# A change to a kernel

A Trainium2 kernel in Tile for eight cores. Each change is traced through the code before it is run; then its result is given, and at the end why.

## The inputs

From the reference program:

~~~python
D_MODEL = 1024
BATCH = 1
SEQ = 512
DEPTH = 1
HEAD_DIM = 64
D_PLE = 256
A_WIDTH = D_MODEL // 2
A_HEADS = A_WIDTH // HEAD_DIM
MOBA_BLOCK = 256
MOBA_TOPK = 3
Q_BLOCK = 128
REL_BUCKETS = 32
REL_MAX_DIST = 128
B_WIDTH = D_MODEL // 4
POOL_WINDOWS = (2, 4, 8, 16)
B_GROUPS = len(POOL_WINDOWS)
B_GROUP = B_WIDTH // B_GROUPS
C_WIDTH = D_MODEL // 4
C_HEADS = C_WIDTH // HEAD_DIM
SGU_CHUNK = 128
D_MIX = A_WIDTH + B_WIDTH + C_WIDTH
IN_WIDTHS = (A_WIDTH,) * 4 + (B_WIDTH,) * 2 + (C_WIDTH,) * 3
D_IN = sum(IN_WIDTHS)
EPS = 1e-6
NEG = -1e30
kernel_name = "hybrid_moba_pool_sgu_trunk"
_drawn_inputs = setup_float32
def setup_float32(seed: int = 0) -> dict:
    key = jax.random.key(0)
    ks = jax.random.split(key, 14)
    f32 = jnp.float32
    T = SGU_CHUNK
    return {
        'x': jax.random.normal(ks[0], (BATCH, SEQ, D_MODEL), f32),
        'p': jax.random.normal(ks[1], (DEPTH, BATCH, SEQ, D_PLE), f32),
        'norm_g': 1.0 + 0.1 * jax.random.normal(ks[2], (DEPTH, D_MODEL), f32),
        'w_in': jax.random.normal(ks[3], (DEPTH, D_MODEL, D_IN), f32) * D_MODEL ** -0.5,
        'w_out': jax.random.normal(ks[4], (DEPTH, D_MIX, D_MODEL), f32) * D_MIX ** -0.5,
        'rel_bias': 0.5 * jax.random.normal(ks[5], (REL_BUCKETS, A_HEADS), f32),
        'pool_w': jax.random.normal(ks[6], (DEPTH, B_GROUPS, B_GROUP, B_GROUP), f32) * B_GROUP ** -0.5,
        'pool_scale': 1.0 + 0.1 * jax.random.normal(ks[7], (DEPTH, B_WIDTH), f32),
        'sgu_w': jax.random.normal(ks[8], (DEPTH, C_HEADS, T, T), f32) * T ** -0.5,
        'sgu_b': 1.0 + 0.1 * jax.random.normal(ks[9], (DEPTH, C_HEADS, T), f32),
        'ple_w': jax.random.normal(ks[10], (DEPTH, D_PLE, D_MODEL), f32) * D_PLE ** -0.5,
        'ple_gate_w': jax.random.normal(ks[11], (DEPTH, D_MODEL, D_MODEL), f32) * D_MODEL ** -0.5,
        'final_g': 1.0 + 0.1 * jax.random.normal(ks[12], (D_MODEL,), f32),
    }
def setup_float32(seed=0):
    import zlib
    import numpy as np
    out = dict(_drawn_inputs(seed))
    spreads = {}
    factors = {}
    for name, (base, spread) in spreads.items():
        noise = np.random.default_rng([zlib.crc32(name.encode()), seed]).standard_normal(out[name].shape)
        drawn = base * np.exp(spread * noise) if base else spread * noise
        out[name] = __import__('jax').numpy.asarray(drawn.astype(out[name].dtype))
    for name, factor in factors.items():
        out[name] = (out[name] * factor).astype(out[name].dtype)
    return out
def setup_inputs():
    return {k: jnp.asarray(v).astype(jnp.bfloat16) for k, v in setup_float32(0).items()}
~~~

## The kernel

This version passes the check below. Lines that stand in the diff are not repeated here, as marked.

~~~python
import math
# ... lines 2 to 7 stand in the diff
OP = mybir.AluOpType
AX = mybir.AxisListType
GROUPS = [list(range(8))]
CORES = ("core_a", "core_b", "hbm")
NEG = -1.0e30
EPS = 1e-6
# ... lines 14 to 21 stand in the diff
    return np.ascontiguousarray(np.asarray(a, np.float32).astype(ml_dtypes.bfloat16))
def _bucket(n):
    n = np.asarray(n)
    nf = np.maximum(n, 1).astype(np.float32)
    large = 16 + (np.log(nf / np.float32(16)) / np.float32(math.log(8.0)) * np.float32(16)).astype(np.int32)
    return np.where(n < 16, n, np.minimum(large, 31))
def _constants():
    ident = np.eye(128, dtype=np.float32)
    oh = np.zeros((32, 256), np.float32)
    oh[_bucket(255 - np.arange(256)), np.arange(256)] += 1.0
    oh[31] -= 1.0
    band = np.zeros((4, 128, 384), np.float32)
    s, t = np.arange(128)[:, None], np.arange(128)[None, :]
    for i, w in enumerate(WINDOWS):
        inside = (t - s >= 0) & (t - s < w)
# ... lines 37 to 172 stand in the diff
        R = T("R", [128, 8, 64], F32)
        with tc.collective(replica_groups=GROUPS, shared_outs=[R[:]], sems=1) as cc:
            (sem,) = cc.sems
# ... lines 176 to 242 stand in the diff
            nc.vector.bn_aggr(mv[:, i, :], BST[:, :, 6 * i : 6 * i + 6])
        vare = T("vare", [128, 4], F32)
        nc.vector.tensor_scalar(vare[:], mv[:, :, 1], EPS, None, op0=OP.add)
        rstd = T("rstd", [128, 4], F32)
# ... lines 247 to 356 stand in the diff
~~~

## The check

Each version is built for the chip and then run in the instruction-level simulator with its race detector on. The run must end, and the outputs must be finite and agree with the reference within bounds. A version can fail by a data race, a semaphore race, a deadlock, NaN or inf, wrong values, a read of memory that it has not written, or a refusal by the build. The simulator fills memory that was never written with NaN and refuses most reads of bytes that still belong to an earlier tile. Tile gives a tile its slot at its first write; tiles of one tag take their slots in the order in which the code first writes them, while other ready work may be reordered; a deadlock over slots is found when the kernel is built.

## Change 1, to the kernel above

~~~diff
--- before.py
+++ after.py
@@ -2,6 +2,7 @@
 import numpy as np
 import concourse.bass as bass
 from concourse import mybir
+from concourse.libnrt import PhysicalAddress, get_dma_mask_from_physical, logical_to_physical_core_id
 BF = mybir.dt.bfloat16
 F32 = mybir.dt.float32
 ACT = mybir.ActivationFunctionType
@@ -14,8 +15,12 @@
 WINDOWS = (2, 4, 8, 16)
 def input_shard_spec():
     return {
-        "p": (None, None, CORES, None),
+        "p": (None, None, ("core_a", "core_b"), None),
         "rel_bias": (None, CORES),
+        "w_out": (None, None, "hbm"),
+        "ple_w": (None, None, "hbm"),
+        "ple_gate_w": (None, None, "hbm"),
+        "final_g": ("hbm",),
     }
 def _bf16(a):
     import ml_dtypes
@@ -37,136 +42,144 @@
         band[i, :, 0:128] = inside / np.minimum(t + 1.0, w) - (s == t)
         band[i, :, 128:256] = inside / w - (s == t)
         band[i, :, 256:384] = (t + 128 - s < w) / w
-    pair = (s % 64 == t % 64).astype(np.float32)
     tril = (t >= s).astype(np.float32)
-    return ident, oh, band, pair, tril
+    return ident, oh, band, tril
+def _route(arm, rank):
+    me = int(arm) % 128
+    phys = logical_to_physical_core_id(arm.logical - arm.logical % 8 + rank)
+    mask = 0xFFFF if phys == me else get_dma_mask_from_physical(me, phys)
+    return phys % 8, PhysicalAddress.from_phys(phys).rid, mask, bin(mask).count("1")
+def _arrivals(arm, dst):
+    base = arm.logical - arm.logical % 8
+    to = logical_to_physical_core_id(base + dst)
+    total = 0
+    for r in range(8):
+        frm = logical_to_physical_core_id(base + r)
+        total += 16 if frm == to else bin(get_dma_mask_from_physical(frm, to)).count("1")
+    return total
 def kernel(tc, ins, outs):
     nc = tc.nc
-    ident_np, oh_np, band_np, pair_np, tril_np = _constants()
+    ident_np, oh_np, band_np, tril_np = _constants()
     cb_d = nc.inline_tensor(_bf16(np.concatenate([ident_np, tril_np, ident_np[::-1]], 1)), name="c_bf")
     oh_d = nc.inline_tensor(_bf16(oh_np), name="c_oh")
     band_d = nc.inline_tensor(_bf16(band_np.reshape(4 * 128, 384)), name="c_band")
-    pair_d = nc.inline_tensor(np.ascontiguousarray(np.concatenate([pair_np, ident_np], 1)), name="c_pair")
     out = outs[0]
     x, w_in = ins["x"], ins["w_in"]
     pid = nc.sync.partition_id()
+    E = mybir.EngineType
     from contextlib import ExitStack
     with ExitStack() as st:
         sb = st.enter_context(tc.sbuf_pool(name="sb", bufs=1))
         ps = st.enter_context(tc.psum_pool(name="ps", bufs=1))
+        st.enter_context(tc.manual_schedule(engines={E.PE, E.Activation, E.DVE, E.SP}))
         def T(name, shape, dt=BF):
             return sb.tile(shape, dt, name=name)
-        bank_n = [0]
-        def bank(name, tag, shape, dt=F32, bufs=2):
+        def bank(name, tag, shape, dt=F32, bufs=1):
             return ps.tile(shape, dt, name=name, tag=tag, bufs=bufs)
         cb = T("cb", [128, 384])
         ident, tril, flip = cb[:, 0:128], cb[:, 128:256], cb[:, 256:384]
-        gT = T("gT", [128, 8])
+        rows = T("rows", [9, 128])
+        xo = T("xo", [64, 1024])
         xt = T("xt", [128, 4, 1024])
-        xo = T("xo", [128, 512])
-        W = T("W", [128, 8, 512])
+        Wqk = T("Wqk", [128, 8, 128])
+        Wv = T("Wv", [128, 8, 96])
+        Wx = T("Wx", [128, 8, 128])
+        Wg = T("Wg", [128, 8, 128])
         relb = T("relb", [32, 1])
         oh = T("oh", [32, 256])
-        pf = T("pf", [128, 256], F32)
-        pairm, identf = pf[:, 0:128], pf[:, 128:256]
         band = T("band", [128, 384])
         wp = T("wp", [64, 32])
-        psc = T("psc", [128, 1])
-        wsT = T("wsT", [128, 128])
         ws = T("ws", [128, 128])
         bs = T("bs", [1, 128])
-        po = T("po", [64, 256])
-        wo = T("wo", [128, 8, 1024])
-        wg = T("wg", [128, 8, 1024])
-        wple = T("wple", [128, 2, 1024])
+        po = T("po", [128, 256])
+        xr = T("xr", [128, 512])
+        wo = T("wo", [128, 8, 512])
+        wg = T("wg", [128, 8, 512])
+        wple = T("wple", [128, 2, 512])
         fg = T("fg", [128, 512])
-        def wview(off, width):
-            return w_in[0, :, bass.ds(off, width)].rearrange("(k p) c -> p k c", p=128)
+        Bf = T("Bf", [128, 512])
+        grow = T("grow", [1, 384])
+        OB = T("OB", [128, 8, 512])
+        SQ = T("SQ", [128, 8], F32)
+        wv4 = w_in[0, :, 0:2048].rearrange("(k p) (b c) -> p k b c", p=128, b=4)
+        w32 = w_in[0, :, 2304:3328].rearrange("(k p) (b c) -> p k b c", p=128, b=4)
+        wpl = w_in[0, :, 2048:2304].rearrange("(k p) c -> p k c", p=128)
+        xq = x[0].rearrange("(i p) c -> p i c", p=128)
+        def load_x(q):
+            nc.sync.dma_start(out=xt[:, :, q * 256 : (q + 1) * 256], in_=xq[:, :, q * 256 : (q + 1) * 256])
+        def load_qk(a, b):
+            for j in range(2):
+                nc.sync.dma_start(out=Wqk[:, a:b, 64 * j : 64 * j + 64], in_=wv4[:, a:b, j, bass.ds(pid * 64, 64)])
         nc.scalar.dma_start(out=cb[:], in_=cb_d[:, :])
-        nc.scalar.dma_start(out=pf[:], in_=pair_d[:, :])
-        for q in range(4):
-            nc.sync.dma_start(
-                out=xt[:, :, q * 256 : (q + 1) * 256],
-                in_=x[0, :, q * 256 : (q + 1) * 256].rearrange("(i p) c -> p i c", p=128),
-            )
-            if q == 0:
-                for h in range(2):
-                    nc.sync.dma_start(out=xo[64 * h : 64 * h + 64, :], in_=x[0, bass.ds(pid * 64, 64), 512 * h : 512 * h + 512])
-        with nc.allow_non_contiguous_dma(reason="per-channel scales"):
-            nc.gpsimd.dma_start(out=gT[:], in_=ins["norm_g"][0].rearrange("(k p) -> p k", p=128))
-            nc.sync.dma_start(out=psc[64:96, :], in_=ins["pool_scale"][0, bass.ds(pid * 32, 32)].unsqueeze(1))
+        nc.sync.dma_start(out=xo[:], in_=x[0, bass.ds(pid * 64, 64), :])
+        load_x(0)
+        load_x(1)
+        load_qk(0, 4)
+        load_x(2)
+        load_x(3)
+        load_qk(4, 8)
+        nc.gpsimd.memset(rows[:], 0.0)
+        nc.gpsimd.dma_start(out=rows[0:8, :], in_=ins["norm_g"][0].rearrange("(k p) -> k p", p=128))
+        ppid = nc.gpsimd.partition_id()
+        nc.gpsimd.dma_start(out=rows[8:9, 64:96], in_=ins["pool_scale"][:, bass.ds(ppid * 32, 32)])
         nc.gpsimd.dma_start(out=relb[:], in_=ins["rel_bias"][:, :])
         nc.gpsimd.dma_start(out=oh[:], in_=oh_d[:, :])
-        nc.sync.dma_start(out=W[:, :, 0:64], in_=wview(pid * 64, 64))
-        nc.sync.dma_start(out=W[:, :, 64:128], in_=wview(pid * 64 + 512, 64))
-        nc.sync.dma_start(out=W[:, :, 384:448], in_=wview(pid * 64 + 1024, 64))
-        nc.sync.dma_start(out=W[:, :, 448:480], in_=wview(pid * 32 + 2816, 32))
-        nc.sync.dma_start(out=W[:, :, 256:320], in_=wview((pid // 2) * 64 + 2048, 64))
-        nc.sync.dma_start(out=W[:, :, 352:384], in_=wview(pid * 32 + 2560, 32))
-        nc.sync.dma_start(out=W[:, :, 128:192], in_=wview(pid * 64 + 1536, 64))
-        nc.sync.dma_start(out=W[:, :, 192:224], in_=wview(pid * 32 + 2304, 32))
-        nc.sync.dma_start(out=W[:, :, 224:256], in_=wview(pid * 32 + 3072, 32))
-        nc.gpsimd.memset(W[:, :, 320:352], 0.0)
-        nc.sync.dma_start(out=band[:], in_=band_d[bass.ds((pid // 2) * 128, 128), :])
-        nc.sync.dma_start(
-            out=wp[:], in_=ins["pool_w"][0, bass.ds(pid // 2, 1), :, bass.ds((pid % 2) * 32, 32)].rearrange("a c d -> (a c) d")
-        )
-        nc.sync.dma_start(out=ws[:], in_=ins["sgu_w"][0, bass.ds(pid // 2, 1)].rearrange("a t s -> (a t) s"))
-        nc.sync.dma_start(out=bs[:], in_=ins["sgu_b"][0, bass.ds(pid // 2, 1), :])
-        nc.scalar.dma_start(out=po[:], in_=ins["p"][0, 0])
-        w_out = ins["w_out"][0]
-        nc.scalar.dma_start(out=wo[0:64, :, :], in_=w_out[0:512, :].rearrange("(k p) n -> p k n", p=64))
-        nc.scalar.dma_start(out=wo[64:96, :, :], in_=w_out[512:768, :].rearrange("(k p) n -> p k n", p=32))
-        nc.scalar.dma_start(out=wo[96:128, :, :], in_=w_out[768:1024, :].rearrange("(k p) n -> p k n", p=32))
-        nc.scalar.dma_start(out=wple[:], in_=ins["ple_w"][0].rearrange("(k p) n -> p k n", p=128))
-        nc.scalar.dma_start(out=wg[:], in_=ins["ple_gate_w"][0].rearrange("(k p) n -> p k n", p=128))
-        for h in range(2):
-            nc.scalar.dma_start(
-                out=fg[64 * h : 64 * h + 64, :],
-                in_=ins["final_g"][512 * h : 512 * h + 512].unsqueeze(0).broadcast_to([64, 512]),
-            )
-        gTf = T("gTf", [128, 8], F32)
-        nc.vector.tensor_copy(gTf[:], gT[:])
+        warm = T("warm", [128, 512])
+        nc.vector.memset(warm[:], 0.0)
         ones_f = T("ones_f", [128, 128], F32)
         nc.gpsimd.memset(ones_f[:], 1.0)
         ones_b = T("ones_b", [1, 128])
         nc.gpsimd.memset(ones_b[:], 1.0)
         mhalf = T("mhalf", [128, 8], F32)
         nc.gpsimd.memset(mhalf[:], -0.5)
-        pscf = T("pscf", [128, 1], F32)
-        nc.vector.tensor_copy(pscf[64:96, :], psc[64:96, :])
-        grow = T("grow", [1, 384])
         nc.gpsimd.memset(grow[:], NEG)
-        pg = bank("pg", "misc", [1, 256])
-        nc.tensor.matmul(pg[:], lhsT=relb[:], rhs=oh[:], start=True, stop=True)
-        nc.vector.tensor_copy(grow[:, 0:256], pg[:])
-        gd = nc.dram_tensor("gd", [1, 384], BF, kind="Internal")
-        nc.gpsimd.dma_start(out=gd[:, :], in_=grow[:])
-        Bf = T("Bf", [128, 512])
         nc.gpsimd.memset(Bf[:, 0:256], 0.0)
-        base = gd[:, :]
-        nc.gpsimd.dma_start(out=Bf[:, 256:512], in_=bass.AP(base.tensor, base.offset, [[1, 128], [1, 256]]))
+        nc.gpsimd.memset(Wx[:, :, 64:96], 0.0)
+        nc.gpsimd.memset(OB[:], 0.0)
+        nc.gpsimd.memset(SQ[:], 0.0)
+        tab = T("tab", [1, 8])
+        nc.scalar.activation(tab[:], warm[0:1, 0:8], ACT.Exp)
+        def keep_warm(n):
+            for _ in range(n):
+                nc.tensor.matmul(junk[:], lhsT=warm[:, 0:128], rhs=warm[:], start=True, stop=True)
+        junk = bank("junk", "b7", [128, 512])
+        keep_warm(6)
+        pv9 = bank("pv9", "b6", [128, 9], BF)
+        nc.tensor.transpose(pv9[:], rows[:], cb[0:9, 0:9])
+        gT = T("gT", [128, 9], F32)
+        nc.vector.tensor_copy(gT[:], pv9[:])
+        sq = T("sq", [64, 1024])
+        ss = T("ss", [64, 2], F32)
+        nc.scalar.activation(sq[:, 0:512], xo[:, 0:512], ACT.Square, scale=1.0 / 32, accum_out=ss[:, 0:1])
+        nc.vector.scalar_tensor_tensor(
+            sq[:, 512:1024], xo[:, 512:1024], 1.0 / 1024, xo[:, 512:1024], op0=OP.mult, op1=OP.mult, accum_out=ss[:, 1:2]
+        )
+        ms = T("ms", [64, 1], F32)
+        nc.vector.tensor_scalar(ms[:], ss[:, 0:1], EPS, ss[:, 1:2], op0=OP.add, op1=OP.add)
+        rr = T("rr", [64, 1], F32)
+        nc.gpsimd.tensor_tensor(rr[:], ms[:], mhalf[0:64, 0:1], op=OP.pow)
         xT = T("xT", [128, 8, 512])
-        for k in range(8):
-            pt = bank(f"pt{k}", "misc", [128, 512], BF)
+        pqk = bank("pqk", "b4", [128, 512])
+        def transpose_x(k):
+            pt = bank(f"pt{k}", f"b{k % 4}", [128, 512], BF)
             for i in range(4):
                 nc.tensor.transpose(pt[:, i * 128 : (i + 1) * 128], xt[:, i, k * 128 : (k + 1) * 128], ident)
             if k % 2 == 0:
-                nc.scalar.mul(xT[:, k, :], pt[:], gTf[:, k : k + 1])
+                nc.vector.tensor_scalar(xT[:, k, :], pt[:], gT[:, k : k + 1], None, op0=OP.mult)
             else:
-                nc.vector.tensor_scalar(xT[:, k, :], pt[:], gTf[:, k : k + 1], None, op0=OP.mult)
-        sq = T("sq", [128, 512])
-        ss = T("ss", [128, 1], F32)
-        nc.scalar.activation(sq[:], xo[:], ACT.Square, accum_out=ss[:])
-        pss = bank("pss", "misc", [128, 1])
-        nc.tensor.matmul(pss[:], lhsT=pairm, rhs=ss[:], start=True, stop=True)
-        ms = T("ms", [128, 1], F32)
-        nc.vector.tensor_scalar(ms[:], pss[:], 1.0 / 1024, EPS, op0=OP.mult, op1=OP.add)
-        rr = T("rr", [128, 1], F32)
-        nc.gpsimd.tensor_tensor(rr[:], ms[:], mhalf[:, 0:1], op=OP.pow)
+                nc.scalar.mul(xT[:, k, :], pt[:], gT[:, k : k + 1])
+        def proj(p_, W, k):
+            nc.tensor.matmul(p_[:], lhsT=W[:, k, :], rhs=xT[:, k, :], start=(k == 0), stop=(k == 7))
+        for k in range(4):
+            transpose_x(k)
+        pg = bank("pg", "b5", [1, 256])
+        nc.tensor.matmul(pg[:], lhsT=relb[:], rhs=oh[:], start=True, stop=True)
+        nc.scalar.copy(grow[:, 0:256], pg[:])
+        gd = nc.dram_tensor("gd", [1, 384], BF, kind="Internal")
+        nc.sync.dma_start(out=gd[:, :], in_=grow[:])
         dg = T("dg", [64, 64], F32)
-        nc.vector.tensor_scalar(dg[:], identf[0:64, 0:64], rr[0:64, :], None, op0=OP.mult)
-        prb = bank("prb", "misc", [128, 64])
+        nc.vector.tensor_scalar(dg[:], cb[0:64, 0:64], rr[:], None, op0=OP.mult)
+        prb = bank("prb", "b6", [128, 64])
         nc.tensor.matmul(prb[:], lhsT=ones_f[0:64, :], rhs=dg[:], start=True, stop=True)
         rb = T("rb", [128, 64], F32)
         nc.vector.tensor_copy(rb[:], prb[:])
@@ -176,67 +189,144 @@
             n = cc.remote_dma_broadcast_einops(R[:], rb[:], remote_sem=sem, repeat="R p f -> S p R f")
             cc.wait_inc(sem, n, acquire=[R[:]])
         Rf = R[:].rearrange("p r f -> p (r f)")
-        prt = bank("prt", "misc", [128, 4])
+        nc.gpsimd.tensor_copy(Wv[0:1, 0, 0:1], rb[0:1, 0:1])
+        nc.sync.dma_start(out=Wv[:, :, 0:64], in_=wv4[:, :, 2, bass.ds(pid * 64, 64)])
+        nc.sync.dma_start(out=Wv[:, :, 64:96], in_=w32[:, :, 2, bass.ds(pid * 32, 32)])
+        base = gd[:, :]
+        nc.sync.dma_start(out=Bf[:, 256:512], in_=bass.AP(base.tensor, base.offset, [[1, 128], [1, 256]]))
+        nc.sync.dma_start(out=Wx[:, :, 0:64], in_=wpl[:, :, bass.ds((pid // 2) * 64, 64)])
+        nc.sync.dma_start(out=Wx[:, :, 96:128], in_=w32[:, :, 1, bass.ds(pid * 32, 32)])
+        nc.sync.dma_start(out=Wg[:, :, 0:64], in_=wv4[:, :, 3, bass.ds(pid * 64, 64)])
+        nc.sync.dma_start(out=Wg[:, :, 64:96], in_=w32[:, :, 0, bass.ds(pid * 32, 32)])
+        nc.sync.dma_start(out=Wg[:, :, 96:128], in_=w32[:, :, 3, bass.ds(pid * 32, 32)])
+        nc.sync.dma_start(out=band[:], in_=band_d[bass.ds((pid // 2) * 128, 128), :])
+        nc.sync.dma_start(
+            out=wp[:], in_=ins["pool_w"][0, bass.ds(pid // 2, 1), :, bass.ds((pid % 2) * 32, 32)].rearrange("a c d -> (a c) d")
+        )
+        nc.sync.dma_start(out=ws[:], in_=ins["sgu_w"][0, bass.ds(pid // 2, 1)].rearrange("a t s -> (a t) s"))
+        nc.sync.dma_start(out=bs[:], in_=ins["sgu_b"][0, bass.ds(pid // 2, 1), :])
+        for k in range(4, 8):
+            transpose_x(k)
+            proj(pqk, Wqk, k - 4)
+        for k in range(4, 8):
+            proj(pqk, Wqk, k)
+        prt = bank("prt", "b6", [128, 4])
         for i in range(4):
             nc.tensor.matmul(prt[:, i : i + 1], lhsT=Rf[0:1, i * 128 : (i + 1) * 128], rhs=ones_f[0:1, 0:1], start=True, stop=True)
+        qT = T("qT", [64, 512])
+        kT = T("kT", [64, 512])
+        for c in (slice(0, 256), slice(256, 512)):
+            nc.vector.scalar_tensor_tensor(qT[:, c], pqk[0:64, c], 0.125, Rf[0:64, c], op0=OP.mult, op1=OP.mult)
+            nc.vector.tensor_tensor(kT[:, c], pqk[64:128, c], Rf[64:128, c], op=OP.mult)
         rtok = T("rtok", [128, 4], F32)
         nc.vector.tensor_copy(rtok[:], prt[:])
-        def zT(col, name):
-            p_ = bank(name, "z", [128, 512])
+        pvv = bank("pvv", "b5", [128, 4, 96])
+        for i in range(4):
             for k in range(8):
-                nc.tensor.matmul(p_[:], lhsT=W[:, k, col : col + 128], rhs=xT[:, k, :], start=(k == 0), stop=(k == 7))
-            return p_
-        qT = T("qT", [64, 512])
-        kT = T("kT", [64, 512])
-        pqk = zT(0, "pqk")
-        nc.vector.scalar_tensor_tensor(qT[:], pqk[0:64, :], 0.125, Rf[0:64, :], op0=OP.mult, op1=OP.mult)
-        nc.vector.tensor_tensor(kT[:], pqk[64:128, :], Rf[64:128, :], op=OP.mult)
-        V = T("V", [128, 4, 64])
-        vc = T("vc", [128, 4, 32], F32)
-        pv = bank("pv", "z", [128, 4, 96])
-        for i in range(4):
-            for k in range(8):
-                nc.tensor.matmul(
-                    pv[:, i, :], lhsT=xT[:, k, i * 128 : (i + 1) * 128], rhs=W[:, k, 384:480], start=(k == 0), stop=(k == 7)
-                )
-        for i in range(4):
-            nc.vector.tensor_scalar(V[:, i, :], pv[:, i, 0:64], rtok[:, i : i + 1], None, op0=OP.mult)
-            nc.vector.tensor_scalar(vc[:, i, :], pv[:, i, 64:96], rtok[:, i : i + 1], None, op0=OP.mult)
+                nc.tensor.matmul(pvv[:, i, :], lhsT=xT[:, k, i * 128 : (i + 1) * 128], rhs=Wv[:, k, :], start=(k == 0), stop=(k == 7))
+        V = T("V", [128, 4, 96])
+        nc.vector.tensor_tensor(V[:], pvv[:], rtok[:].unsqueeze(2).broadcast_to([128, 4, 96]), op=OP.mult)
         bst = T("bst", [128, 4, 6], F32)
         for i in range(4):
-            nc.vector.bn_stats(bst[:, i, :], vc[:, i, :])
+            nc.vector.bn_stats(bst[:, i, :], V[:, i, 64:96])
         BST = T("BST", [128, 8, 24], F32)
         with tc.collective(replica_groups=GROUPS, shared_outs=[BST[:]], sems=1) as cc:
             (sem,) = cc.sems
             n = cc.remote_dma_broadcast_einops(BST[:], bst[:].rearrange("p a b -> p (a b)"), remote_sem=sem, repeat="R p f -> S p R f")
             cc.wait_inc(sem, n, acquire=[BST[:]])
-        px = zT(256, "px")
-        xbT = T("xbT", [64, 512])
-        uT = T("uT", [128, 512])
-        nc.vector.tensor_tensor(xbT[:], px[0:64, :], Rf[0:64, :], op=OP.mult)
-        nc.vector.tensor_tensor(uT[96:128, :], px[96:128, :], Rf[96:128, :], op=OP.mult)
-        pgt = zT(128, "pgt")
+        w_out = ins["w_out"][0]
+        hf = pid % 2
+        nc.gpsimd.tensor_copy(wo[0:1, 0, 0:1], bst[0:1, 0, 0:1])
+        nc.sync.dma_start(out=wo[0:64, :, :], in_=w_out[0:512, :].rearrange("(k p) n -> p k n", p=64))
+        nc.sync.dma_start(out=wo[64:96, :, :], in_=w_out[512:768, :].rearrange("(k p) n -> p k n", p=32))
+        nc.sync.dma_start(out=wo[96:128, :, :], in_=w_out[768:1024, :].rearrange("(k p) n -> p k n", p=32))
+        nc.sync.dma_start(out=xr[:], in_=x[0, bass.ds((pid // 2) * 128, 128), bass.ds(hf * 512, 512)])
+        nc.sync.dma_start(out=po[:], in_=ins["p"][0, 0])
+        nc.sync.dma_start(out=wple[:], in_=ins["ple_w"][0].rearrange("(k p) n -> p k n", p=128))
+        wgv = ins["ple_gate_w"][0].rearrange("(s k p) n -> s p k n", s=2, p=128)
+        nc.sync.dma_start(out=wg[:, 0:4, :], in_=wgv[bass.ds(hf, 1)].rearrange("s p k n -> (s p) k n"))
+        nc.sync.dma_start(out=wg[:, 4:8, :], in_=wgv[bass.ds(1 - hf, 1)].rearrange("s p k n -> (s p) k n"))
+        nc.sync.dma_start(out=fg[:], in_=ins["final_g"][:].unsqueeze(0).broadcast_to([128, 512]))
+        S = [None] * 4
+        def scores(i):
+            n = (i + 1) * 128
+            S[i] = bank(f"S{i}", f"b{i}", [128, 512])
+            nc.tensor.matmul(S[i][:, 0:n], lhsT=flip, rhs=Bf[:, 512 - n : 512], start=True, stop=False)
+            nc.tensor.matmul(S[i][:, 0:n], lhsT=qT[:, i * 128 : (i + 1) * 128], rhs=kT[:, 0:n], start=False, stop=True)
+        P = [None] * 4
+        D = [None] * 4
+        rs = T("rs", [128, 4], F32)
+        ri = T("ri", [128, 4], F32)
+        nm = T("nm", [128, 4], F32)
+        def softmax(i):
+            n = (i + 1) * 128
+            nc.vector.reduce_max(nm[:, i : i + 1], S[i][:, 0:n], axis=AX.X, negate=True)
+            P[i] = T(f"P{i}", [128, n])
+            nc.scalar.activation(P[i][:], S[i][:, 0:n], ACT.Exp, bias=nm[:, i : i + 1], accum_out=rs[:, i : i + 1])
+        def diag(i):
+            nc.vector.reciprocal(ri[:, i : i + 1], rs[:, i : i + 1])
+            D[i] = T(f"D{i}", [128, 128])
+            nc.vector.tensor_scalar(D[i][:], ident, ri[:, i : i + 1], None, op0=OP.mult)
+        PT = [None] * 4
+        def probs_t(i):
+            n = (i + 1) * 128
+            pt = bank(f"PTp{i}", f"b{i}", [128, 512])
+            for j in range(i + 1):
+                nc.tensor.matmul(pt[:, j * 128 : (j + 1) * 128], lhsT=P[i][:, j * 128 : (j + 1) * 128], rhs=D[i][:], start=True, stop=True)
+            PT[i] = T(f"PT{i}", [128, n])
+            if i % 2:
+                nc.scalar.copy(PT[i][:], pt[:, 0:n])
+            else:
+                nc.vector.tensor_copy(PT[i][:], pt[:, 0:n])
+        py = bank("py", "b7", [128, 512])
+        def attend(i):
+            for j in range(i + 1):
+                nc.tensor.matmul(
+                    py[0:64, i * 128 : (i + 1) * 128], lhsT=V[:, j, 0:64], rhs=PT[i][:, j * 128 : (j + 1) * 128], start=(j == 0), stop=(j == i)
+                )
+        for i in range(4):
+            scores(i)
+        softmax(3)
+        softmax(2)
+        px = bank("px", "b4", [128, 512])
+        for k in range(8):
+            proj(px, Wx, k)
+        pgt = bank("pgt", "b6", [128, 512])
+        for k in range(8):
+            proj(pgt, Wg, k)
+        diag(3)
+        softmax(1)
+        softmax(0)
+        X3 = T("X3", [128, 512])
+        nc.vector.tensor_tensor(X3[:], px[:], Rf[:], op=OP.mult)
+        diag(2)
+        diag(1)
+        diag(0)
         gh = T("gh", [128, 512])
+        nc.vector.scalar_tensor_tensor(gh[:], pgt[:], 0.5, Rf[:], op0=OP.mult, op1=OP.mult)
         th = T("th", [128, 512])
-        sg = T("sg", [128, 512])
-        nc.vector.scalar_tensor_tensor(gh[:], pgt[:], 0.5, Rf[:], op0=OP.mult, op1=OP.mult)
         nc.scalar.activation(th[:], gh[:], ACT.Tanh)
-        nc.vector.scalar_tensor_tensor(sg[:], th[:], 1.0, gh[:], op0=OP.add, op1=OP.mult)
-        nc.vector.tensor_scalar(sg[64:96, :], sg[64:96, :], pscf[64:96, :], None, op0=OP.mult)
-        nc.vector.tensor_tensor(sg[96:128, :], sg[96:128, :], uT[96:128, :], op=OP.mult)
-        pa = bank("pa", "misc", [128, 4, 32])
-        for i in range(4):
-            nc.tensor.matmul(pa[:, i, :], lhsT=xbT[:, i * 128 : (i + 1) * 128], rhs=wp[:], start=True, stop=True)
+        probs_t(3)
+        probs_t(2)
+        pa = bank("pa", "b5", [128, 4, 32])
+        for i in range(4):
+            nc.tensor.matmul(pa[:, i, :], lhsT=X3[0:64, i * 128 : (i + 1) * 128], rhs=wp[:], start=True, stop=True)
         A = T("A", [128, 4, 32])
         nc.scalar.copy(A[:], pa[:])
-        py2 = bank("py2", "y2", [128, 512], bufs=1)
-        for i in range(4):
-            o = py2[64:96, i * 128 : (i + 1) * 128]
+        probs_t(1)
+        probs_t(0)
+        sg = T("sg", [128, 512])
+        nc.vector.scalar_tensor_tensor(sg[:], th[:], 1.0, gh[:], op0=OP.add, op1=OP.mult)
+        nc.gpsimd.tensor_scalar(sg[64:96, :], sg[64:96, :], gT[64:96, 8:9], None, op0=OP.mult)
+        nc.gpsimd.tensor_tensor(sg[96:128, :], sg[96:128, :], X3[96:128, :], op=OP.mult)
+        for i in range(4):
+            o = py[64:96, i * 128 : (i + 1) * 128]
             nc.tensor.matmul(o, lhsT=A[:, i, :], rhs=band[:, 0:128] if i == 0 else band[:, 128:256], start=True, stop=(i == 0))
             if i:
                 nc.tensor.matmul(o, lhsT=A[:, i - 1, :], rhs=band[:, 256:384], start=False, stop=True)
-        pws = bank("pws", "misc", [128, 128], BF)
+        pws = bank("pws", "b4", [128, 128], BF)
         nc.tensor.transpose(pws[:], ws[:], ident)
+        wsT = T("wsT", [128, 128])
         nc.vector.tensor_tensor(wsT[:], pws[:], tril, op=OP.mult)
         mv = T("mv", [128, 4, 2], F32)
         for i in range(4):
@@ -247,110 +337,106 @@
         nc.gpsimd.tensor_tensor(rstd[:], vare[:], mhalf[:, 0:4], op=OP.pow)
         vn = T("vn", [128, 4, 32])
         for i in range(4):
-            nc.vector.tensor_scalar(vn[:, i, :], vc[:, i, :], mv[:, i, 0:1], rstd[:, i : i + 1], op0=OP.subtract, op1=OP.mult)
-        for i in range(4):
-            o = py2[96:128, i * 128 : (i + 1) * 128]
+            nc.vector.tensor_scalar(vn[:, i, :], V[:, i, 64:96], mv[:, i, 0:1], rstd[:, i : i + 1], op0=OP.subtract, op1=OP.mult)
+        for i in (3, 2, 1, 0):
+            attend(i)
+        for i in range(4):
+            o = py[96:128, i * 128 : (i + 1) * 128]
             nc.tensor.matmul(o, lhsT=vn[:, i, :], rhs=wsT[:], start=True, stop=False)
             nc.tensor.matmul(o, lhsT=ones_b[0:1, 0:32], rhs=bs[:], start=False, stop=True)
-        yT = T("yT", [128, 8, 64])
-        yTf = yT[:].rearrange("p r f -> p (r f)")
-        pya = bank("pya", "ya", [64, 512], bufs=1)
-        for i in range(4):
-            n = (i + 1) * 128
-            S = bank(f"S{i}", "S", [128, 512])
-            nc.tensor.matmul(S[:, 0:n], lhsT=flip, rhs=Bf[:, 512 - n : 512], start=True, stop=False)
-            nc.tensor.matmul(S[:, 0:n], lhsT=qT[:, i * 128 : (i + 1) * 128], rhs=kT[:, 0:n], start=False, stop=True)
-            nm = T(f"nm{i}", [128, 1], F32)
-            nc.vector.reduce_max(nm[:], S[:, 0:n], axis=AX.X, negate=True)
-            P = T(f"P{i}", [128, n])
-            rs = T(f"rs{i}", [128, 1], F32)
-            nc.scalar.activation(P[:], S[:, 0:n], ACT.Exp, bias=nm[:], accum_out=rs[:])
-            ri = T(f"ri{i}", [128, 1], F32)
-            nc.vector.reciprocal(ri[:], rs[:])
-            di = T(f"di{i}", [128, 128])
-            nc.vector.tensor_scalar(di[:], ident, ri[:], None, op0=OP.mult)
-            pt = bank(f"PTp{i}", "S", [128, 512])
-            for j in range(i + 1):
-                nc.tensor.matmul(pt[:, j * 128 : (j + 1) * 128], lhsT=P[:, j * 128 : (j + 1) * 128], rhs=di[:], start=True, stop=True)
-            PT = T(f"PT{i}", [128, n])
-            if i % 2:
-                nc.scalar.copy(PT[:], pt[:, 0:n])
-            else:
-                nc.vector.tensor_copy(PT[:], pt[:, 0:n])
-            for j in range(i + 1):
-                nc.tensor.matmul(
-                    pya[:, i * 128 : (i + 1) * 128], lhsT=V[:, j, :], rhs=PT[:, j * 128 : (j + 1) * 128], start=(j == 0), stop=(j == i)
-                )
-        nc.vector.tensor_tensor(yTf[64:128, :], py2[64:128, :], sg[64:128, :], op=OP.mult)
-        nc.vector.tensor_tensor(yTf[0:64, :], pya[:], sg[0:64, :], op=OP.mult)
-        Y = T("Y", [128, 8, 64])
+        yT = T("yT", [128, 4, 2, 128])
+        for i in range(4):
+            c = slice(i * 128, (i + 1) * 128)
+            nc.vector.tensor_tensor(
+                yT[:, i],
+                py[:, c].unsqueeze(1).broadcast_to([128, 2, 128]),
+                sg[:, c].unsqueeze(1).broadcast_to([128, 2, 128]),
+                op=OP.mult,
+            )
+        Y = T("Y", [128, 8, 128])
         with tc.collective(replica_groups=GROUPS, shared_outs=[Y[:]], sems=1) as cc:
             (sem,) = cc.sems
-            n = cc.remote_dma_broadcast_einops(Y[:], yT[:], remote_sem=sem, rearrange="R p S f -> S p R f")
+            n = cc.remote_dma_broadcast_einops(
+                Y[:], yT[:].rearrange("p a b f -> p (a b) f"), remote_sem=sem, rearrange="R p S f -> S p R f"
+            )
             cc.wait_inc(sem, n, acquire=[Y[:]])
-        pp = bank("pp", "misc", [128, 2, 64], BF)
+        pp = bank("pp", "b5", [128, 2, 128], BF)
         for k in range(2):
-            nc.tensor.transpose(pp[:, k, :], po[:, k * 128 : (k + 1) * 128], cb[0:64, 0:64])
-        pT = T("pT", [128, 2, 64])
+            nc.tensor.transpose(pp[:, k, :], po[:, k * 128 : (k + 1) * 128], ident)
+        pT = T("pT", [128, 2, 128])
         nc.vector.tensor_copy(pT[:], pp[:])
-        pple = bank("pple", "z", [128, 512])
-        for h in range(2):
-            for k in range(2):
-                nc.tensor.matmul(
-                    pple[64 * h : 64 * h + 64, :], lhsT=pT[:, k, :], rhs=wple[:, k, 512 * h : 512 * h + 512], start=(k == 0), stop=(k == 1)
-                )
+        pple = bank("pple", "b6", [128, 512])
+        for k in range(2):
+            nc.tensor.matmul(pple[:], lhsT=pT[:, k, :], rhs=wple[:, k, :], start=(k == 0), stop=(k == 1))
         ple = T("ple", [128, 512])
         nc.scalar.mul(ple[:], pple[:], 0.5)
-        ph = bank("ph", "y2", [128, 512], bufs=1)
-        for h in range(2):
-            o = ph[64 * h : 64 * h + 64, :]
-            nc.tensor.matmul(o, lhsT=cb[:, 64 * h : 64 * h + 64], rhs=xo[:], start=True, stop=False)
+        ph = bank("ph", "b3", [128, 512])
+        nc.tensor.matmul(ph[:], lhsT=ident, rhs=xr[:], start=True, stop=False)
+        pht = [bank(f"pht{a}", f"b{a}", [128, 2, 128]) for a in range(2)]
+        hT = T("hT", [128, 4, 128])
+        for j in range(4):
+            o = pht[j // 2][:, j % 2, :]
+            nc.tensor.matmul(o, lhsT=xr[:, j * 128 : (j + 1) * 128], rhs=ident, start=True, stop=False)
+            for k in range(8):
+                nc.tensor.matmul(o, lhsT=wo[:, k, j * 128 : (j + 1) * 128], rhs=Y[:, k, :], start=False, stop=(k == 7))
+        nc.scalar.copy(hT[:, 0:2], pht[0][:])
+        nc.vector.tensor_copy(hT[:, 2:4], pht[1][:])
+        hO = T("hO", [128, 4, 128])
+        with tc.collective(replica_groups=GROUPS, shared_outs=[hO[:]], sems=1) as cc:
+            (sem,) = cc.sems
+            for arm in tc.SwitchCoreId([E.Pool], n=128):
+                pnc, rid, mask, cnt = _route(arm, arm.logical % 8 ^ 1)
+                cc.remote_dma(hO[:], hT[:], remote_sem=sem, pid=pnc, routing_id=rid, dma_engine_mask=mask)
+                cc.wait_inc(sem, cnt, acquire=[hO[:]])
         for k in range(8):
+            nc.tensor.matmul(ph[:], lhsT=Y[:, k, :], rhs=wo[:, k, :], start=False, stop=False)
+        pgg = bank("pgg", "b4", [128, 512])
+        for k in range(4):
+            nc.tensor.matmul(pgg[:], lhsT=hT[:, k, :], rhs=wg[:, k, :], start=(k == 0), stop=False)
+        for k in range(4):
+            nc.tensor.matmul(pgg[:], lhsT=hO[:, k, :], rhs=wg[:, 4 + k, :], start=False, stop=(k == 3))
+        tg = T("tg", [128, 512])
+        u = T("u", [128, 512])
+        hg = T("hg", [128, 512])
+        s2 = T("s2", [128, 2], F32)
+        halves = (slice(0, 256), slice(256, 512))
+        for a, c in enumerate(halves):
+            nc.scalar.activation(tg[:, c], pgg[:, c], ACT.Tanh, scale=0.5)
+            nc.vector.scalar_tensor_tensor(u[:, c], tg[:, c], 1.0, ple[:, c], op0=OP.add, op1=OP.mult)
+            nc.tensor.matmul(ph[:, c], lhsT=ident, rhs=u[:, c], start=False, stop=True)
+        sq2 = T("sq2", [128, 512])
+        for a, c in enumerate(halves):
+            nc.vector.tensor_tensor(hg[:, c], ph[:, c], fg[:, c], op=OP.mult)
+            nc.scalar.activation(sq2[:, c], ph[:, c], ACT.Square, scale=1.0 / 32, accum_out=s2[:, a : a + 1])
+        sqs = T("sqs", [128, 1], F32)
+        nc.vector.tensor_tensor(sqs[:], s2[:, 0:1], s2[:, 1:2], op=OP.add)
+        with tc.collective(replica_groups=GROUPS, shared_outs=[OB[:], SQ[:]], sems=3) as cc:
+            semA, semB, semS = cc.sems
+            for arm in tc.SwitchCoreId([E.Pool], n=128):
+                me = arm.logical % 8
+                pnc, rid, mask, cnt = _route(arm, 0)
+                to = dict(pid=pnc, routing_id=rid, dma_engine_mask=mask)
+                cc.remote_dma(OB[:, me, 0:256], hg[:, 0:256], remote_sem=semA, **to)
+                cc.remote_dma(SQ[:, me : me + 1], sqs[:], remote_sem=semS, **to)
+                cc.remote_dma(OB[:, me, 256:512], hg[:, 256:512], remote_sem=semB, **to)
+                if me == 0:
+                    total = _arrivals(arm, 0)
+                    cc.wait_inc(semA, total, acquire=[OB[:, :, 0:256]])
+                    cc.wait_inc(semS, total, acquire=[SQ[:]])
+                    cc.wait_inc(semB, total, acquire=[OB[:, :, 256:512]])
+                else:
+                    cc.wait_entry_barrier(synchronizes=[])
+        SQv = SQ[:].rearrange("p (a b) -> p a b", b=2)
+        ms2 = T("ms2", [128, 4], F32)
+        nc.vector.scalar_tensor_tensor(ms2[:], SQv[:, :, 0], EPS, SQv[:, :, 1], op0=OP.add, op1=OP.add)
+        rf = T("rf", [128, 4], F32)
+        nc.gpsimd.tensor_tensor(rf[:], ms2[:], mhalf[:, 0:4], op=OP.pow)
+        FO = T("FO", [128, 4, 2, 512])
+        OBv = OB[:].rearrange("p (a b) f -> p a b f", b=2)
+        for c in halves:
+            for a in range(4):
+                nc.vector.tensor_scalar(FO[:, a, :, c], OBv[:, a, :, c], rf[:, a : a + 1], None, op0=OP.mult)
             for h in range(2):
-                o = ph[64 * h : 64 * h + 64, :]
-                nc.tensor.matmul(o, lhsT=Y[:, k, :], rhs=wo[:, k, 512 * h : 512 * h + 512], start=False, stop=(k == 7))
-        hb = T("hb", [128, 512])
-        nc.scalar.copy(hb[:, 0:256], ph[:, 0:256])
-        nc.vector.tensor_copy(hb[:, 256:512], ph[:, 256:512])
-        pht = bank("pht", "misc", [128, 4, 128], BF)
-        for j in range(4):
-            nc.tensor.transpose(pht[:, j, :], hb[:, j * 128 : (j + 1) * 128], ident)
-        hT = T("hT", [128, 4, 128])
-        nc.scalar.copy(hT[:, 0:2], pht[:, 0:2])
-        nc.vector.tensor_copy(hT[:, 2:4], pht[:, 2:4])
-        pgg = bank("pgg", "z", [128, 512])
-        for i, (s, j) in enumerate((s, j) for s in range(2) for j in range(4)):
-            for h in range(2):
-                nc.tensor.matmul(
-                    pgg[64 * h : 64 * h + 64, :],
-                    lhsT=hT[:, j, 64 * s : 64 * s + 64],
-                    rhs=wg[:, 4 * s + j, 512 * h : 512 * h + 512],
-                    start=(i == 0),
-                    stop=(i == 7),
+                nc.sync.dma_start(
+                    out=out[0].rearrange("(a t) (h f) -> h t a f", a=4, h=2)[h][:, :, c], in_=FO[:, :, h, c]
                 )
-        tg = T("tg", [128, 512])
-        nc.scalar.activation(tg[:], pgg[:], ACT.Tanh, scale=0.5)
-        u = T("u", [128, 512], F32)
-        nc.vector.scalar_tensor_tensor(u[:], tg[:], 1.0, ple[:], op0=OP.add, op1=OP.mult)
-        h2 = T("h2", [128, 512], F32)
-        nc.vector.tensor_tensor(h2[:], u[:], ph[:], op=OP.add)
-        sq2 = T("sq2", [128, 512])
-        ss2 = T("ss2", [128, 1], F32)
-        nc.scalar.activation(sq2[:], h2[:], ACT.Square, accum_out=ss2[:])
-        ps2 = bank("ps2", "misc", [128, 1])
-        nc.tensor.matmul(ps2[:], lhsT=pairm, rhs=ss2[:], start=True, stop=True)
-        ms2 = T("ms2", [128, 1], F32)
-        nc.vector.tensor_scalar(ms2[:], ps2[:], 1.0 / 1024, EPS, op0=OP.mult, op1=OP.add)
-        rr2 = T("rr2", [128, 1], F32)
-        nc.gpsimd.tensor_tensor(rr2[:], ms2[:], mhalf[:, 0:1], op=OP.pow)
-        ob = T("ob", [128, 512])
-        nc.vector.scalar_tensor_tensor(ob[:], h2[:], rr2[:], fg[:], op0=OP.mult, op1=OP.mult)
-        OB = T("OB", [128, 8, 512])
-        with tc.collective(replica_groups=GROUPS, shared_outs=[OB[:]], sems=1) as cc:
-            (sem,) = cc.sems
-            n = cc.remote_dma_broadcast_einops(OB[:], ob[:], remote_sem=sem, repeat="R p f -> S p R f")
-            cc.wait_inc(sem, n, acquire=[OB[:]])
-        for h in range(2):
-            nc.sync.dma_start(
-                out=out[0].rearrange("(c t) (h f) -> h t c f", c=8, h=2)[h], in_=OB[64 * h : 64 * h + 64]
-            )
~~~

### Trace

1. Hunks in order.
 - Imports; shard spec: `p` over four pairs, and the columns of `w_out`, `ple_w`, `ple_gate_w`, `final_g` over `hbm`.
 - `pair` leaves `_constants`; `_route` and `_arrivals` appear.
 - Pools: `manual_schedule` on PE, Activation, DVE, SP; PSUM tags become `b0`..`b7`, bufs=1; weights split into `Wqk`, `Wv`, `Wx`, `Wg`.
 - Head: `rows` transposed into `gT`, `xo` as [64,1024], `junk` matmuls, transposes on `b0`..`b3`.
 - After `R`: two Pool `tensor_copy` writes in front of the `Wv` and `wo` loads; reordered attention; `py` in `b7`.
 - Tail: `Y` [128,8,128], `hO` exchange by `remote_dma`, `OB`/`SQ` gathered on core 0, `FO` stored.

2. PSUM space: eight tags with one buffer each, each at most 512 fp32 columns. That is eight banks, exactly the PSUM the Trainium skill states. `pvv` is 4·96·4 = 1536 bytes and fits one bank.

3. Can the fixed orders and one-slot tags block? Tenants by first write: `b4` pqk, px, pws, pgg; `b5` pg, pvv, pa, pp; `b6` pv9, prb, prt, pgt, pple; `b7` junk, py; `b0` pt0, pt4, S0, PTp0, pht0; `b1` likewise with pht1; `b2` pt2, pt6, S2, PTp2; `b3` pt3, pt7, S3, PTp3, ph.
 - First trip: pt4 needs pt0's reader, the DVE scale for k=0, which DVE reaches after the `ss` work on `xo`. That needs only loads.
 - Middle: px needs the qT and kT reads of pqk, which wait for `R`; all are before px on DVE. pgt needs `rtok` to have read prt; also earlier.
 - PTp3 needs the max and Exp of S3. DVE runs max3, max2, reciprocal3; ACT runs exp3 first. PE issues px and pgt in between, whose operands are Wx, Wg and xT. DVE's X3 then waits for px, already ahead of probs_t(3) on PE.
 - ACT: exp3, exp2, exp1, exp0, th, PT3, A, PT1. DVE: gh, PT2, PT0, sg. PE: probs 3, probs 2, pa, probs 1, probs 0. Each wait points backwards in every list.
 - Last: pws after X3, pgg after wsT, ph after PT3's copy, pple after gh. No cycle appears.

4. Can SP block on the Pool copies? `nc.gpsimd.tensor_copy(Wv[0:1, 0, 0:1], rb[0:1, 0:1])` precedes the Wv DMA, so SP waits for rb. The chain to rb is xo, ss, ms, rr, dg, prb, all from earlier loads. `gd` waits for `grow`, fed by relb and oh on the Pool queue. The wo copy needs bst, which needs Wv, already issued by SP. The marker bytes are overwritten by the following DMA through a tracked write-after-write, so no value leaks.

5. Are all bytes written before use? `rows` is zeroed, then rows 0:8 take norm_g and row 8 columns 64:96 take pool_scale; after the transpose `gT[64:96, 8:9]` holds the scale. Wx columns 0:64 and 96:128 come by DMA and 64:96 by memset. Wg is covered by 64+32+32 and Wv by 64+32. Bf 0:256 is memset and 256:512 comes from gd, loaded after the gd store on tracked DRAM. The nine-column bf16 transpose has an odd count; the Trainium skill's PSUM page says the half-word after the last element is zeroed, and that half-word lies outside the nine read.

6. Offsets: `w32` spans 2304:3328 in four blocks, giving 2304, 2560, 2816, 3072, equal to the old offsets for gate, u, v and gate. `wv4` gives 0, 512, 1024, 1536; `wpl` starts at 2048. All agree.

7. Norm: Square with scale 1/32 gives x²/1024; the DVE half multiplies by 1/1024; `ms` adds both and EPS. This needs `accum_out` of `scalar_tensor_tensor` to sum, which the printed lines do not settle but the use implies. The two SBUF inputs start in the same quadrant.

8. Accumulation in shared banks: `py` has attention in quadrants 0 and 1, pooling in 2, SGU in 3. Zero regions are per bank and quadrant by the Trainium skill's PSUM page, and within a quadrant each column group finishes before the next start. `pvv` and `pht` also run groups one after another. `ph` opens with the identity matmul, takes eight wo terms, then u per half; no other start touches `b3` meanwhile. Could DVE and ACT collide when both read `ph`? Tile orders same-bank accesses of two engines, so this closes.

9. Data exchange: `yT[:, i]` holds token block i twice, so destination S gets block S//2, matching xr rows `(pid // 2) * 128` and `po`. wo, wple and fg hold column half hbm, the fastest axis, matching `hf`. hT is the own half transposed: xr block by identity plus woᵀY. The partner, rank^1, has the same tokens and the other half; wg[:,0:4] takes rows of half hf and wg[:,4:8] those of 1-hf. pgg is then complete.

10. Semaphore counts: `hO` waits for `cnt`, the popcount of the outgoing mask, while arrivals follow the partner's mask. Are they equal? The two are an HBM pair; the printed code does not show the masks, and nothing suggests unequal sizes. For OB, `_arrivals` sums the incoming masks for core 0, self counted as 16 as in `_route`. semA, semB and semS each carry one transfer per sender, so no wait can be met by another transfer's increments.

11. OB on other cores: memset zeros, SQ zeros, ms2 = EPS, finite rf, and zeros in FO. Their stores of `out` are zeros where earlier every core stored the result. Does that fail? Core 0 alone gathers all eight slots: me//2 is the token block and me%2 the half, matching OBv, SQv and the `(a t) (h f)` store. Which core's output is compared is not printed; the explicit gather suggests core 0. OB and SQ memsets are ordered before the collective through `shared_outs`, and the arms without a wait take `wait_entry_barrier`.

12. Operands: no Pool instruction touches PSUM; V, X3, yT have one PSUM input each; PSUM outputs come from PE only. PSUM collisions are tracked by Tile.

13. Weighing: no certain fault was found. The riskiest new access is the read of OB and SQ after the rooted gather, closed by `total` with separate semaphores and the full `acquire` on core 0. The remaining doubt is over the peer-mask symmetry and the zero outputs elsewhere. The forecast is a pass.

Verdict before the run: it passes the check (chance of passing: 73 in 100).

### Result

The version failed with a semaphore race.

~~~text
concourse.bass_interp.WorkerRaceCondition: Worker process crashed during simulation: 1 (exit code 1), 2 (exit code 1), 3 (exit code 1), 4 (exit code 1), 5 (exit code 1), 6 (exit code 1), 7 (exit code 1), 8 (exit code 1)
Worker 1 raised bass_rust.SemaphoreRace: core 3 (I-831) increments semaphore 255:monotonic_255 from 64 to 66 and is ordered neither after Pool (I-549)'s wait for it >= 64 nor after core 0 (I-538) (incremented it to 50), core 6 (I-538) (incremented it to 52), core 3 (I-538) (incremented it to 54), core 2 (I-538) (incremented it to 56), core 1 (I-538) (incremented it to 58), core 5 (I-538) (incremented it to 60), core 4 (I-538) (incremented it to 62), core 7 (I-538) (incremented it to 64), which that wait counted: on hardware it may land first and be what that wait saw instead.
(The other workers' errors are in this exception's `raised`, and on stderr.)
~~~

## Trying a fix

Eight signals of 2 (I-538 on every core) raise semaphore 255 from 48 to 64, which the receiver's Pool awaits (I-549). The printed waits on data are only declared, so this is likely the entry barrier's counter: R, BST, Y, hO make 4 × 16 = 64. Core 3's I-831, 64 to 66, is then its ready signal for OB. The hO collective exchanges data only with `arm.logical % 8 ^ 1`, so core 3 may reach OB having heard from core 2 alone, while other signals are still travelling to the receiver. The broadcasts hear from all eight. The change added that pairwise collective. A repair must put every core's hO barrier wait before any OB signal: a small all-core broadcast with a blocking wait inside hO, keeping the pair exchange.

~~~diff
--- before.py
+++ after.py
@@ -383,6 +383,9 @@
         nc.vector.tensor_copy(hT[:, 2:4], pht[1][:])
         hO = T("hO", [128, 4, 128])
-        with tc.collective(replica_groups=GROUPS, shared_outs=[hO[:]], sems=1) as cc:
-            (sem,) = cc.sems
+        Z = T("Z", [128, 8, 128])
+        with tc.collective(replica_groups=GROUPS, shared_outs=[hO[:], Z[:]], sems=2) as cc:
+            sem, semZ = cc.sems
+            n = cc.remote_dma_broadcast_einops(Z[:], hT[:, 0, :], remote_sem=semZ, repeat="R p f -> S p R f")
+            cc.wait_inc(semZ, n, acquire=[Z[:]], block_collective=True)
             for arm in tc.SwitchCoreId([E.Pool], n=128):
                 pnc, rid, mask, cnt = _route(arm, arm.logical % 8 ^ 1)
~~~

Each core sends its slice of `Z` after its own barrier wait, and Pool holds the `hO` send until all eight slices have landed. Whatever then leads to the OB signal follows every core's wait at 64. `Z` costs 2 KiB per partition, which fits. A new risk is a broadcast beside switch arms in one collective. The masks of step 10 also remain unproved. Chance of passing: 66 in 100.

The patched version stopped with an error in the simulator.

~~~text
concourse.bass_interp.WorkerFailure: Worker process crashed during simulation: 1 (exit code 1), 2 (exit code 1), 3 (exit code 1), 5 (exit code 1), 6 (exit code 1), 7 (exit code 1), 8 (exit code 1)
Worker 1 raised RuntimeError: I-826: start=False matmul into ph_494 outside an open accumulation group in that PSUM bank (none started, already stopped, or the data belongs to another group): missing start=True?
(The other workers' errors are in this exception's `raised`, and on stderr.)
~~~

### A second try, on top of the first

The semaphore race is not reported this time, so the first patch may have closed it, though the stop may precede the `OB` signals; another fault now shows. I-826 on worker 1 is a `start=False` matmul into `ph` with no open group in that bank. The identity matmul on `xr` opens the group over all 512 columns and eight `wo` terms keep it open. Then the loop over `halves` adds `u[:, c]` twice, each with `stop=True`. Half 0 closes the group; half 1 likely is I-826 and finds it "already stopped". Stopping only on half 1 would also answer this, but one full-width matmul after the loop matches the range that was opened and does not rest on how sub-ranges are tracked. `py`, `pvv`, `pa` and `pht` restart with `start=True` for each range, so they lack this slip.

~~~diff
--- before.py
+++ after.py
@@ -407,5 +407,5 @@
             nc.scalar.activation(tg[:, c], pgg[:, c], ACT.Tanh, scale=0.5)
             nc.vector.scalar_tensor_tensor(u[:, c], tg[:, c], 1.0, ple[:, c], op0=OP.add, op1=OP.mult)
-            nc.tensor.matmul(ph[:, c], lhsT=ident, rhs=u[:, c], start=False, stop=True)
+        nc.tensor.matmul(ph[:], lhsT=ident, rhs=u[:], start=False, stop=True)
         sq2 = T("sq2", [128, 512])
         for a, c in enumerate(halves):
~~~

The group on `ph` is opened once, extended by eight terms and closed once, all over the same columns, with the same sum. Both halves of `u` are written before the matmul, and every read of `ph` stands after it, so no new dependency cycle arises. What remains is what this stop may have hidden: the `OB` signals, the count `cnt` and the comparison of outputs on cores other than core 0. Chance of passing: 66 in 100.

The patched version passed the check.

The run confirms that the check passes with both patches together; neither was run alone to the end, and the patched version was not run on a chip. The first try said that core 3 may have heard from core 2 alone. That holds only for the data: the barrier signals of `hO` reach core 3's own counter from all eight cores, but this says nothing about whether the same cores' signals have landed at the receiver. Nor must a repair put the barrier waits first, as that try said: it is enough that each `OB` signal is ordered after the `hO` signals which the receiver's wait counts. The broadcast puts real order before the next signals, but more than needed: each `hO` send now also waits for the `Z` slices of all eight cores. Placed after the switch, it would leave the pair send free (not run).

## Why change 1 failed

The deciding rule is the detector's, as its message states it: an increment must be ordered after the earlier wait, or after the increments that wait counted. Before the change each printed collective was a broadcast among all of `GROUPS`, so data from all eight cores stood between one round and the next. The pair exchange removed that.

The second fault has its own rule: in the simulator, for matmuls called as in this kernel, a `stop=True` matmul closes the accumulation group in its bank on the partitions it writes, and a later `start=False` matmul there with no new `start=True` before it is refused, even on other columns. The Trainium skill's PSUM page says that the last-matmul flag has no observable effect on hardware, so that early stop alone would not change the sum.

On a chip nothing printed shows harm from the race either: an `hO` send released early would write a buffer with its own name that nothing else writes (not run). So only the checker objects.

The trace in hindsight. Step 10 is where the trace fell short of the race. It counted `cnt`, `total`, semA, semB and semS and closed with "no wait can be met by another transfer's increments". It never counted the entry barriers. Step 11 even cited `wait_entry_barrier` without asking which semaphore it reads or who else raises it.

The clue was printed: three collectives call `remote_dma_broadcast_einops`, the fourth calls `cc.remote_dma` to a single peer, and a fifth follows in the same group. The question to ask was what a core knows about the other six when it signals the fifth round.

Step 8 listed the matmuls into `ph` and looked only for another start in `b3`. It did not ask which matmul stops the group, and "u per half" stops it twice.

Step 13 therefore ranked the wrong places as riskiest. The patched version keeps the pair's masks and the zeros stored by the other cores and passes, so neither doubt was a fault in this check. The space and slot findings of steps 2 and 3 hold.

To carry over. When a change puts an exchange that does not join all the cores, such as a pairwise one, among the collectives of one group, check the entry-barrier count as well as the data semaphores: is a core's next barrier signal ordered, at each receiver, after the receiver's wait for the current round or after the signals which that wait counts? And when an accumulation opened by one `start=True` matmul is continued by columns inside its bank, check that only its last matmul stops the group; column ranges that each open their own group, one after another, may each stop it.
